# A change to a kernel

A Trainium2 kernel in raw Bass. Each change is traced through the code before it is run; then its result is given, and at the end why.

## The inputs

From the reference program:

~~~python
D_MODEL = 1024
BATCH = 1
SEQ = 256
DEPTH = 2
CTX_LEN = 256
GRID_W = 64
N_MOD = 9
NORM_EPS = 1e-6
D_FF = 2816
ATTN_HEADS = 8
ATTN_KV_HEADS = 2
ATTN_GROUP = ATTN_HEADS // ATTN_KV_HEADS
ATTN_HEAD_DIM = 128
WINDOW = 128
ATTN_BLOCK = 128
ROPE_THETA = 10000.0
GLA_HEADS = 4
GLA_KEY_DIM = 128
GLA_VALUE_DIM = 256
GLA_GATE_RANK = 16
GLA_GATE_TEMP = 16.0
GLA_CHUNK = 64
ATTN_Q_W = ATTN_HEADS * ATTN_HEAD_DIM
ATTN_KV_W = ATTN_KV_HEADS * ATTN_HEAD_DIM
GLA_K_W = GLA_HEADS * GLA_KEY_DIM
GLA_V_W = GLA_HEADS * GLA_VALUE_DIM
CTX_SIDE_COLS = (ATTN_KV_W, ATTN_KV_W, GLA_K_W, GLA_V_W, GLA_GATE_RANK, GLA_GATE_RANK)
QUERY_SIDE_COLS = (ATTN_Q_W, GLA_K_W, GLA_V_W, D_MODEL, D_MODEL)
N_CTX_SIDE = sum(CTX_SIDE_COLS)
IN_COLS = N_CTX_SIDE + sum(QUERY_SIDE_COLS)
kernel_name = 'hybrid_flow_backbone_block'
_drawn_inputs = setup_inputs
def setup_inputs(seed: int = 0) -> dict:
    key = jax.random.key(seed)
    ks = jax.random.split(key, 24)
    f32 = jnp.float32
    def nrm(k, shape, scale):
        return jax.random.normal(k, shape, f32) * scale
    return {
        'x': nrm(ks[0], (BATCH, SEQ, D_MODEL), 1.0),
        'c': nrm(ks[1], (BATCH, D_MODEL), 1.0),
        'ctx': nrm(ks[2], (BATCH, CTX_LEN, D_MODEL), 1.0),
        'c_ctx': nrm(ks[3], (D_MODEL,), 1.0),
        'w_mod': nrm(ks[4], (DEPTH, D_MODEL, N_MOD * D_MODEL), 0.5 * D_MODEL ** -0.5),
        'b_mod': nrm(ks[5], (DEPTH, N_MOD * D_MODEL), 0.02),
        'norm_w': 1.0 + nrm(ks[6], (DEPTH, 3, D_MODEL), 0.02),
        'ffn1_w13': nrm(ks[7], (DEPTH, D_MODEL, 2 * D_FF), D_MODEL ** -0.5),
        'ffn1_w2': nrm(ks[8], (DEPTH, D_FF, D_MODEL), D_FF ** -0.5),
        'ffn2_w13': nrm(ks[9], (DEPTH, D_MODEL, 2 * D_FF), D_MODEL ** -0.5),
        'ffn2_w2': nrm(ks[10], (DEPTH, D_FF, D_MODEL), D_FF ** -0.5),
        'w_in': nrm(ks[11], (DEPTH, D_MODEL, IN_COLS), D_MODEL ** -0.5),
        'q_norm_w': 1.0 + nrm(ks[12], (DEPTH, ATTN_HEAD_DIM), 0.02),
        'k_norm_w': 1.0 + nrm(ks[13], (DEPTH, ATTN_HEAD_DIM), 0.02),
        'attn_sink': nrm(ks[14], (DEPTH, ATTN_HEADS), 0.5),
        'gla_gate_w_fwd': nrm(ks[15], (DEPTH, GLA_GATE_RANK, GLA_K_W), GLA_GATE_RANK ** -0.5),
        'gla_gate_b_fwd': nrm(ks[16], (DEPTH, GLA_K_W), 0.1),
        'gla_gate_w_bwd': nrm(ks[17], (DEPTH, GLA_GATE_RANK, GLA_K_W), GLA_GATE_RANK ** -0.5),
        'gla_gate_b_bwd': nrm(ks[18], (DEPTH, GLA_K_W), 0.1),
        'gla_norm_w': 1.0 + nrm(ks[19], (DEPTH, GLA_VALUE_DIM), 0.02),
        'w_branch_attn': nrm(ks[20], (DEPTH, ATTN_Q_W, D_MODEL), ATTN_Q_W ** -0.5),
        'w_branch_gla': nrm(ks[21], (DEPTH, GLA_V_W, D_MODEL), GLA_V_W ** -0.5),
        'w_out': nrm(ks[22], (DEPTH, D_MODEL, D_MODEL), D_MODEL ** -0.5),
    }
def setup_inputs(seed=0):
    import zlib
    import numpy as np
    out = dict(_drawn_inputs(seed))
    spreads = {}
    factors = {'norm_w': 6.308,
     'q_norm_w': 8.0,
     'k_norm_w': 8.0,
     'attn_sink': 8.0,
     'gla_gate_w_fwd': 2.927,
     'gla_gate_b_fwd': 8.0,
     'gla_gate_w_bwd': 2.771,
     'gla_gate_b_bwd': 8.0,
     'gla_norm_w': 8.0}
    for name, (base, spread) in spreads.items():
        noise = np.random.default_rng([zlib.crc32(name.encode()), seed]).standard_normal(out[name].shape)
        drawn = base * np.exp(spread * noise) if base else spread * noise
        out[name] = jnp.asarray(drawn.astype(out[name].dtype))
    for name, factor in factors.items():
        out[name] = (out[name] * factor).astype(out[name].dtype)
    return out
~~~

## The kernel

This version passes the check below. Parts that the changes do not touch are left out, as marked.

~~~python
from contextlib import ExitStack
import numpy as np
import concourse.bass as bass
import concourse.mybir as mybir
F32 = mybir.dt.float32
F32R = mybir.dt.float32r
U8 = mybir.dt.uint8
ALU = mybir.AluOpType
ACT = mybir.ActivationFunctionType
AX = mybir.AxisListType
P = 128
D = 1024
LN_EXP = "natural_log_exp_and_others"
KT = D // P
S = 256
T2 = 2 * S
NTB = T2 // P
DEPTH = 2
N_MOD = 9
EPS = 1e-6
D_FF = 2816
# ... lines 22 to 31 left out
UW = 256
UN = KT * UW
# ... lines 34 to 62 left out
START = schedule()
# ... lines 64 to 80 left out
def hybrid_backbone(nc, a, out):
    ctx = ExitStack()
    with ctx:
        def sb(name, shape, dt=F32, stack=ctx):
            return stack.enter_context(nc.sbuf_tensor(name, shape, dt))
        def sem(name):
            return ctx.enter_context(nc.semaphore(name))
        PS = ctx.enter_context(nc.psum_tensor("PS", [P, 8, 512], F32))
        xT = sb("xT", [P, KT, T2])
        hH = sb("hH", [P, KT, T2], F32R)
        hL = sb("hL", [P, KT, T2], F32R)
        raw = sb("raw", [P, 2, UN])
        WH = sb("WH", [P, 2, UN], F32R)
        WL = sb("WL", [P, 2, UN], F32R)
# ... lines 95 to 102 left out
        ident = sb("ident", [P, P])
# ... lines 104 to 121 left out
        with ExitStack() as r:
            xin = sb("xin", [P, NTB, D], stack=r)
            rows = sb("rows", [P, 4, P], stack=r)
# ... lines 125 to 132 left out
        with ExitStack() as r:
# ... lines 134 to 148 left out
            with ExitStack() as r2:
# ... lines 150 to 155 left out
                with ExitStack() as r3:
                    lrT = sb("lrT", [P, T2], F32R, stack=r3)
                    gkq = sb("gkq", [P, 2, 2, T2], stack=r3)
                    gvn = sb("gvn", [P, NTB, DV], stack=r3)
# ... lines 160 to 165 left out
                    st = sb("st", [P, 6, DV], stack=r3)
                    dec = sb("dec", [P, 2, NTB], stack=r3)
        const_in = sem("const_in")
# ... lines 169 to 174 stand in the diff
        gw_zero = sem("gw_zero")
        gw_hi = sem("gw_hi")
        gw_lo = sem("gw_lo")
# ... lines 178 to 180 left out
        raw_in = [sem("raw_in0"), sem("raw_in1")]
        hi_ready = sem("hi_ready")
        lo_ready = sem("lo_ready")
        half_done = sem("half_done")
        y_done = sem("y_done")
        out_half = sem("out_half")
        vec_t = sem("vec_t")
        vec_ready = sem("vec_ready")
        cond_silu = sem("cond_silu")
# ... lines 190 to 202 left out
        x_t = sem("x_t")
        x_ready = sem("x_ready")
# ... lines 205 to 211 left out
        sq_done = sem("sq_done")
# ... lines 213 to 218 left out
        h_hi = sem("h_hi")
        h_ready = sem("h_ready")
# ... lines 221 to 223 left out
        gate_in = [sem("gate_in0"), sem("gate_in1")]
# ... lines 225 to 242 left out
        ident_in = sem("ident_in")
# ... lines 244 to 296 left out
        w13_d = [a[w][l].rearrange("(k p) c -> p k c", p=P) for l in range(DEPTH) for w in ("ffn1_w13", "ffn2_w13")]
# ... lines 298 to 301 left out
        def half(t, par, e, rows):
            if rows:
                return t[:, par, e * UN // 2:(e + 1) * UN // 2]
            return t[:, par, :].rearrange("p (k e c) -> p e k c", k=KT, e=2)[:, e]
# ... lines 306 to 343 left out
            return t[:, par, :].rearrange("p (k c) -> p k c", k=KT)[:, :, 2 * RANK * at:2 * RANK * (at + count)]
        def conditions(v):
            return range(1 if v >= X_ONLY else 2)
# ... lines 347 to 353 stand in the diff
        def norm_tokens(n):
            return T2 if n < 5 else S
        def halves(n):
            cs = range(norm_tokens(n) // S)
            return [(kt, c) for kt in range(FULL[n]) for c in cs] + [(kt, c) for c in cs for kt in range(FULL[n], KT)]
        def half_at(n, kt, c):
            return sum(len(halves(m)) for m in range(n)) + halves(n).index((kt, c)) + 1
        def adds_c(n):
            return (ADDED - 1) * (n - n // 3)
# ... lines 363 to 368 stand in the diff
            l, j = divmod(n, 3)
            u = START[("attn_proj", l)] if j == 1 else START[("ffn_in", 2 * l + j // 2)]
            return u, u + 1
        PAIR_OF = {START[("ffn_in", k)] + f: (f % 2, GROUPS * k + f // 2 + 1) for k in range(2 * DEPTH) for f in range(FT)}
# ... lines 373 to 382 stand in the diff
                dst = raw[:, n % 2, :].rearrange("p (k c) -> p k c", k=shape)
                sp.dma_start(dst, view).then_inc(raw_in[n % 2], 16)
            def load_pair(n, f, view):
                if n >= 2:
                    sp.wait_ge(lo_ready, 2 * n - 2)
                dst = raw[:, n % 2, :].rearrange("p (k e c) -> p e k c", k=KT, e=2)
                sp.dma_start(dst[:, 0], view[:, :, f * P:(f + 1) * P]).then_inc(raw_in[n % 2], 16)
                sp.dma_start(dst[:, 1], view[:, :, D_FF + f * P:D_FF + (f + 1) * P]).then_inc(gate_in[f % 2], 16)
            def load_first(kt, part):
                src = a["w_mod"][0][kt * P:(kt + 1) * P, 0:MW].rearrange("p (v e c) -> p e v c", v=2, e=2)[:, part]
                sp.dma_start(first_view(kt, part), src).then_inc(mfirst_in[part][kt], 16)
            def load_mod(p):
                (l, j), kt = divmod(FIRST_MODS + p // KT, N_MOD), p % KT
                if p == KT * (MODS_IN_FFN[1][0] - FIRST_MODS):
                    sp.wait_ge(br_done, 2 * KT)
                if p == KT * (LAST_MOD - FIRST_MODS):
                    sp.wait_ge(br_done, 4 * KT)
                if p < 2:
                    sp.wait_ge(mod_mm, p + 1)
# ... lines 402 to 413 stand in the diff
            for dst, name in ((swap, "c_swap"), (ropeC, "c_cos"), (ropeS, "c_sin"), (amask, "c_amask")):
                sp.dma_start(dst[:], a[name]).then_inc(const_in, 16)
            def load_gates(l):
                sp.wait_ge(gw_zero, l + 1)
                sp.dma_start(gw_raw[0:RANK, 0, :], a["gla_gate_w_fwd"][l]).then_inc(gw_in, 16)
                sp.dma_start(gw_raw[RANK:2 * RANK, 1, :], a["gla_gate_w_bwd"][l]).then_inc(gw_in, 16)
            for k in range(2 * DEPTH):
                l = k // 2
                if k % 2 == 1:
                    n = START[("attn_proj", l)]
                    cols = [COL["av"], COL["ak"]] + [COL["aq"] + j * UW for j in range(4)]
# ... lines 425 to 434 left out
                    sp.wait_ge(lo_ready, 2 * n - 2)
                    sp.dma_start(low_rank(raw, n % 2), win_d[l][:, :, COL["lr"]:COL["lr"] + 2 * RANK]).then_inc(raw_in[n % 2], 16)
# ... lines 437 to 459 left out
                for f in range(FT + 2):
# ... lines 461 to 465 left out
                    if k == 3 and f == 3:
                        sp.wait_ge(m_ready, DEPTH * KT)
# ... lines 468 to 474 left out
            for b in range(4):
                tok, own = b // 2, slice(b % 2 * 512, (b % 2 + 1) * 512)
                sp.wait_ge(out_ready, b + 1)
                sp.dma_start(out[0][tok * P:(tok + 1) * P, own], xout[:, tok, own]).then_inc(out_in_dram, 16)
            sp.wait_ge(out_in_dram, 16 * 4)
        @block.gpsimd
        def _(pool):
# ... lines 482 to 484 left out
            def diffs(l, q):
# ... lines 486 to 493 left out
                for v, m in enumerate(LEVELS):
# ... lines 495 to 506 left out
                    nc.gpsimd.tensor_tensor(ov[:, 1, :, 0, :], bv[:, 1, :, 0, :], bm, ALU.subtract).then_inc(lv_diff, 1)
# ... lines 508 to 514 left out
            for l in range(DEPTH):
# ... lines 516 to 518 left out
                nc.gpsimd.memset(gw_raw[:], 0.0).then_inc(gw_zero, 1)
                add_squares(3 * l + 1)
                for h in range(GH):
# ... lines 522 to 527 stand in the diff
            act.dma_start(rows[0:48, 3, :], a["norm_w"].rearrange("l j (r p) -> (l j r) p", p=P)).then_inc(rows_in, 16)
            for at, name in ((Q_NORM, "q_norm_w"), (K_NORM, "k_norm_w"), (BIAS_F, "gla_gate_b_fwd"),
                             (BIAS_B, "gla_gate_b_bwd"), (GLA_NORM, "gla_norm_w")):
                src = a[name].rearrange("l (r p) -> (l r) p", p=P)
                act.dma_start(rows[64 + at:64 + at + src.shape[0], 3, :], src).then_inc(rows_in, 16)
            def prep(n, rows=False, only=None):
                if n >= N_UNITS:
                    return
                act.wait_ge(raw_in[n % 2], (n // 2 + 1) * 16)
                if n >= 2:
                    act.wait_ge(half_done, 2 * n - 2)
                for e in range(2) if only is None else (only,):
                    if e and n in PAIR_OF:
# ... lines 541 to 547 stand in the diff
            act.wait_ge(eps_ready, 1)
            def square(n, kt, c=None):
                a0, a1 = (0, norm_tokens(n)) if c is None else (c * S, (c + 1) * S)
                act.wait_ge(x_ready, half_at(n, kt, a1 // S - 1))
                nc.scalar.activation(sq[:, kt, a0:a1], xT[:, kt, a0:a1], ACT.Square).then_inc(sq_done, (a1 - a0) // S)
            def norm(n):
                l, j = divmod(n, 3)
# ... lines 555 to 562 stand in the diff
                    if j != 2:
                        for kt in range(WAIT_C[n]):
                            square(n, kt, 1)
                def log(c):
                    own = slice(c * S, (c + 1) * S)
                    act.wait_ge(ss_done, 2 * n + c + 1)
                    nc.scalar.activation(rstd[:, own], PS[:, sum_bank(n, c), own], ACT.Ln, bias=epsc[:, 0:1], scale=1.0 / D).then_inc(ln_done, 1)
                def root(c):
                    own = slice(c * S, (c + 1) * S)
                    act.wait_ge(ln_done, 2 * n + c + 1)
                    nc.scalar.activation(rstd[:, own], rstd[:, own], ACT.Exp, scale=-0.5).then_inc(rstd_done, 1)
                def high(kt, c):
                    own = slice(c * S, (c + 1) * S)
                    shift = mod[:, (N_MOD * l + 3 * j) * KT + kt, c:c + 1]
                    if n == 0:
                        act.wait_ge(xn_done, first_at(kt, c))
                        nc.scalar.copy(hH[:, kt, own], sq[:, kt, own]).then_inc(h_hi, 1)
                        return
                    act.wait_ge(xn_done, norm_at(n, kt, c))
# ... lines 582 to 596 stand in the diff
                    return
                for kt in range(KT):
                    high(kt, 0)
                    if n and two and kt == 0:
                        square(n, WAIT_C[n], 1)
# ... lines 602 to 604 left out
                if n:
                    prep(second, only=0)
                    for kt in range(WAIT_C[n] + 1, KT):
                        square(n, kt, 1)
# ... lines 609 to 613 left out
            def ffn(k):
# ... lines 615 to 617 left out
                for i in range(GROUPS):
# ... lines 619 to 621 left out
                    act.wait_ge(half_done, 2 * (u + 1))
# ... lines 623 to 626 left out
                    if k == 3 and i in (1, 2):
                        act.wait_ge(out_t, i)
                        nc.scalar.copy(x_tok[i - 1], PS[:, 2 + 2 * i:4 + 2 * i, :].rearrange("p a (b c) -> p (a b) c", b=2)).then_inc(xtok_done, 1)
                    act.wait_ge(half_done, 2 * (u + 2))
                    nc.scalar.activation(sg[:, 1, 0:T], PS[:, 1, 0:T], ACT.Silu).then_inc(silu_done, 1)
                    act.wait_ge(gated_b, g + 1)
                    nc.scalar.copy(hidH[:, 2 * i:2 * i + 2, 0:T], sg[:, :, 0:T]).then_inc(hid_hi, 1)
# ... lines 634 to 638 left out
            def attn_proj(l):
                n = START[("attn_proj", l)]
                act.wait_ge(half_done, 2 * (n + 1))
                for b in (0, 2):
                    nc.scalar.copy(vH[:, b:b + 2, :], PS[:, 2 * b:2 * b + 2, 0:UW]).then_inc(v_hi, 1)
                def squares(j):
                    act.wait_ge(half_done, 2 * (n + j + 1))
# ... lines 646 to 658 left out
                def split(j):
                    for e, (t, T) in enumerate(qk_tiles(l, j)):
                        act.wait_ge(qk_rot, t + 1)
                        dst = kH[:, e, 0:T] if j == 1 else actH[:, 2 * (j - 2) + e, 0:T]
                        nc.scalar.copy(dst, qn[:, e, 0:T]).then_inc(qk_hi, 1)
# ... lines 664 to 684 left out
            def exps(l, i):
                A0, (kv, qb) = set0[l], SETS[l][i]
                k0, nkb = keys(qb)
# ... lines 688 to 695 left out
            def attention(l):
# ... lines 697 to 707 left out
                for i, (kv, qb) in enumerate(sets):
                    k0, nkb = keys(qb)
# ... lines 710 to 772 left out
            def gla_head(l, h, n):
# ... lines 774 to 847 left out
                act.wait_ge(half_done, 2 * (n + 4))
# ... lines 849 to 859 left out
            def gla(l):
# ... lines 861 to 863 left out
                for pr in range(2):
                    for z in range(2):
# ... lines 866 to 874 left out
                        act.wait_ge(half_done, 2 * (u + 1))
# ... lines 876 to 903 left out
        def _(dve):
            def prep(n, rows=False, only=None):
                if n >= N_UNITS:
                    return
                for e in range(2) if only is None else (only,):
# ... lines 909 to 923 stand in the diff
                if first and p:
                    dve.wait_ge(mod_turned, p // KT)
# ... lines 926 to 959 left out
            def first_scaled(c, k0, k1):
                own = slice(c * S, (c + 1) * S)
                dve.wait_ge(ss_done, c + 1)
                dve.wait_ge(rstd_done, c + 1)
                for kt in range(k0, k1):
                    nc.vector.tensor_tensor(sq[:, kt, own], xT[:, kt, own], rstd[:, own], ALU.mult).then_inc(xr_done, 1)
            def first_norm(c, part):
                own = slice(c * S, (c + 1) * S)
                dve.wait_ge(coef_ready, part + 1)
                dve.wait_ge(xr_done, FIRST_SCALED[part][c])
# ... lines 970 to 972 left out
                def low(kt):
                    dve.wait_ge(h_hi, first_at(kt, c))
# ... lines 975 to 983 stand in the diff
                if v > FIRST_MODS:
                    dve.wait_ge(mod_sum, v - FIRST_MODS)
# ... lines 986 to 991 left out
            def mod_columns(v):
                dve.wait_ge(mod_sum, v - 1)
                own = slice(KT * v, KT * (v + 1))
                for g in range(P // 32):
                    lanes = slice(32 * g, 32 * g + 32)
                    if v >= X_ONLY:
                        total = PS[lanes, 5, 0:32].rearrange("p (k g) -> p k g", g=4)[:, :, g].unsqueeze(2).to_broadcast([32, KT, 2])
                    else:
# ... lines 1000 to 1019 stand in the diff
                return mod[:, (N_MOD * l + j) * KT:(N_MOD * l + j + 1) * KT, :]
            def norm_coefs(n):
                l, j = divmod(n, 3)
# ... lines 1023 to 1025 left out
            def norm(n):
# ... lines 1027 to 1029 left out
                def scaled(kt, c):
                    own = slice(c * S, (c + 1) * S)
                    nc.vector.scalar_tensor_tensor(sq[:, kt, own], xT[:, kt, own], coefA[:, kt, c:c + 1], rstd[:, own],
                                                   ALU.mult, ALU.mult).then_inc(xn_done, 1)
                def low(kt, c):
                    own = slice(c * S, (c + 1) * S)
                    dve.wait_ge(h_hi, norm_at(n, kt, c))
                    nc.vector.scalar_tensor_tensor(hL[:, kt, own], sq[:, kt, own], shift[:, kt, c:c + 1],
                                                   hH[:, kt, own].bitcast(F32), ALU.add, ALU.subtract).then_inc(h_ready, 1)
# ... lines 1039 to 1065 left out
            def residual(n, kt, c):
                m = n - 1
                dve.wait_ge(coefg_ready, n)
                if m % 3 == 1:
                    u = START[("out", m // 3)]
                    if kt < FULL[n] or norm_tokens(n) == S:
                        dve.wait_ge(half_done, 2 * u + kt + 1)
                    elif (kt, c) == halves(n)[-1]:
                        dve.wait_ge(half_done, 2 * u + KT)
                    else:
                        dve.wait_ge(out_half, 2 * c + kt - FULL[n] + 1)
                else:
                    k = 2 * (m // 3) + m % 3 // 2
                    at = kt if kt < FULL[n] else kt + c * (KT - FULL[n])
                    if (kt, c) == halves(n)[-1]:
                        dve.wait_ge(half_done, 2 * START[("ffn_out", k)] + 2 * GROUPS)
                    else:
                        dve.wait_ge(y_done, (2 * KT - FULL[1] - 1) * k + at + 1)
                own = slice(c * S, (c + 1) * S)
                nc.vector.scalar_tensor_tensor(xT[:, kt, own], PS[:, kt, own], coefG[:, kt, c:c + 1], xT[:, kt, own],
                                               ALU.mult, ALU.add).then_inc(x_ready, 1)
# ... lines 1087 to 1095 left out
                n, steps, ends = START[("ffn_in", k)], mod_steps(k), mod_ends(k)
# ... lines 1097 to 1144 left out
            def attn_proj(l):
# ... lines 1146 to 1172 left out
                def low(j):
                    for e, (t, T) in enumerate(qk_tiles(l, j)):
                        dve.wait_ge(qk_hi, t + 1)
                        hi = kH[:, e, 0:T] if j == 1 else actH[:, 2 * (j - 2) + e, 0:T]
                        lo = kL[:, e, 0:T] if j == 1 else actL[:, 2 * (j - 2) + e, 0:T]
# ... lines 1178 to 1200 left out
            def maxima(l, i):
                A0, (kv, qb) = set0[l], SETS[l][i]
                k0, nkb = keys(qb)
# ... lines 1204 to 1219 left out
            def scale(l, i):
                A0, (kv, qb) = set0[l], SETS[l][i]
                k0, nkb = keys(qb)
# ... lines 1223 to 1232 left out
            def attention(l):
# ... lines 1234 to 1245 left out
                for i, (kv, qb) in enumerate(sets):
                    k0, nkb = keys(qb)
# ... lines 1248 to 1491 left out
        def _(pe):
            mm = nc.tensor.matmul
            def mm3(o, wh, wl, ah, al, start, stop, rest=False):
                mm(o, wh, ah, start=start, stop=False, skip_group_check=rest)
                mm(o, wh, al, start=False, stop=False, skip_group_check=rest)
                return mm(o, wl, ah, start=False, stop=stop, skip_group_check=rest)
            def weights(par):
                return (WH[:, par, :].rearrange("p (k c) -> p k c", k=KT), WL[:, par, :].rearrange("p (k c) -> p k c", k=KT))
            def unit_cols(n, bank, rh, rl, T, tiles=2, step=1, between=None):
                wh, wl = weights(n % 2)
                for m in range(tiles):
# ... lines 1503 to 1514 left out
                    ins.then_inc(half_done, 3 - tiles)
                    if between and m == 0 and tiles == 2:
                        between.pop(0)()
            def tile_cols(n, m, bank, rh, rl, T, k0=0, k1=KT):
                wh, wl = weights(n % 2)
                cols, o = slice(m * P, (m + 1) * P), PS[:, bank, 0:T]
                if k0 == 0:
                    pe.wait_ge(hi_ready, 2 * n + m + 1)
# ... lines 1523 to 1525 left out
                if k0 == 0:
                    pe.wait_ge(lo_ready, 2 * n + m + 1)
                for kt in range(k0, k1):
                    ins = mm(o, wl[:, kt, cols], rh[:, kt, 0:T], start=False, stop=kt == KT - 1)
                if k1 == KT:
                    ins.then_inc(half_done, 1)
            def cols_high(n, kt, c, bank, step=1):
                wh, wl = weights(n % 2)
# ... lines 1534 to 1538 left out
            def cols_low(n, kt, c, end, bank, step=1):
                wh, own = weights(n % 2)[0], slice(c * S, (c + 1) * S)
                for m in range(2):
                    ins = mm(PS[:, bank + m * step, own], wh[:, kt, m * P:(m + 1) * P], hL[:, kt, own], start=False, stop=kt == KT - 1)
                    if end:
                        ins.then_inc(half_done, 1)
            def rows_high(n, kt, c):
                wh, wl = weights(n % 2)
# ... lines 1547 to 1550 left out
            def rows_low(n, kt, c, end):
                wh = weights(n % 2)[0]
                for b in (2 * c, 2 * c + 1):
                    ins = mm(PS[:, (0, 1, 4, 5)[b], 0:UW], hL[:, kt, b * P:(b + 1) * P], wh[:, kt, :], start=False, stop=kt == KT - 1)
                if end:
                    ins.then_inc(half_done, 2)
            def first_two(norm, high, low, bank, way):
                n, cs = next_units(norm)[0], norm_tokens(norm) // S
                wh, wl = weights((n + 1) % 2)
                pe.wait_ge(lo_ready, 2 * n + 2)
                for c in range(cs):
                    own = slice(c * S, (c + 1) * S)
                    for kt in range(KT):
                        pe.wait_ge(h_hi, norm_at(norm, kt, c))
                        high(n, kt, c)
                        if kt:
                            pe.wait_ge(h_ready, norm_at(norm, kt - 1, c))
                            low(n, kt - 1, c, False)
                    pe.wait_ge(h_ready, norm_at(norm, KT - 1, c))
                    low(n, KT - 1, c, c == cs - 1)
                    for m in range(2):
                        cols, o = slice(m * P, (m + 1) * P), PS[:, bank + m * way, own]
                        pe.wait_ge(hi_ready, 2 * n + 2 + m + 1)
                        for kt in range(KT):
                            mm(o, wh[:, kt, cols], hH[:, kt, own], start=kt == 0, stop=False)
                            mm(o, wh[:, kt, cols], hL[:, kt, own], start=False, stop=False)
                        pe.wait_ge(lo_ready, 2 * n + 2 + m + 1)
                        for kt in range(KT):
                            ins = mm(o, wl[:, kt, cols], hH[:, kt, own], start=False, stop=kt == KT - 1)
                        if c == cs - 1:
# ... lines 1581 to 1643 stand in the diff
                for b in range(NTB):
                    o = PS[:, bank + b // 2, b % 2 * UW:b % 2 * UW + UW]
                    for kt in range(KT):
                        mm(o, hH[:, kt, b * P:(b + 1) * P], wh[:, kt, :], start=kt == 0, stop=False)
                        mm(o, hL[:, kt, b * P:(b + 1) * P], wh[:, kt, :], start=False, stop=False)
                    if b == 0:
                        pe.wait_ge(lo_ready, 2 * n + 2)
                    for kt in range(KT):
                        ins = mm(o, hH[:, kt, b * P:(b + 1) * P], wl[:, kt, :], start=False, stop=kt == KT - 1)
                    if between and b < NTB - 1:
                        between.pop(0)()
                ins.then_inc(half_done, 2)
# ... lines 1656 to 1666 left out
            def first_turn(part):
                if part == 0:
                    pe.wait_ge(first_row, 1)
                else:
                    pe.wait_ge(mod_row, 1)
                    pe.wait_ge(mod_done, 1)
                for q in (2 * part, 2 * part + 1):
                    ins = nc.tensor.transpose(PS[:, 5, q * P:(q + 1) * P], mrow[:, q * P:(q + 1) * P], ident[:])
                ins.then_inc(mod_t if part else first_t, 1)
# ... lines 1676 to 1684 left out
                for e in range(2):
                    ins = mm(PS[:, 4 + e, :], ones[:], mod_sums(0)[:, e * 512:(e + 1) * 512], start=True, stop=True)
                ins.then_inc(mod_sum, 1)
# ... lines 1688 to 1706 stand in the diff
                    pe.wait_ge(x_ready, half_at(n, sum_bank(n, c), norm_tokens(n) // S - 1))
                few = (KT - 2, KT - 1, 0) if c else (0, KT - 2, KT - 1)
                first, last = (0, KT - 1) if tiles else (few[0], few[-1])
                for kt in tiles or few:
                    if n and kt == 0 and c and FULL[n] == 0:
# ... lines 1712 to 1714 left out
                    else:
                        pe.wait_ge(sq_done, half_at(n, kt, c))
                    ins = mm(PS[:, sum_bank(n, c), own], ones[:], sq[:, kt, own], start=kt == first, stop=kt == last)
# ... lines 1718 to 1729 stand in the diff
                T, g0 = tokens(k), GROUPS * k
                n, ends = START[("ffn_in", k)], mod_ends(k)
                if k == 0:
# ... lines 1733 to 1744 left out
                def down(g, e, m, a0=0, a1=T):
                    f = 2 * g + e
                    wh = WH[:, (n + g) % 2, :].rearrange("p (k c) -> p k c", k=2)
                    wl = WL[:, (n + g) % 2, :].rearrange("p (k c) -> p k c", k=2)
                    return mm3(PS[:, m, a0:a1], wh[:, e, m * P:(m + 1) * P], wl[:, e, m * P:(m + 1) * P],
                               hidH[:, f, a0:a1], hidL[:, f, a0:a1], f == 0, f == FT - 1, a0 > 0)
                def down_rows(g, e, b):
                    f, tok, own = 2 * g + e, slice(b // 2 * P, (b // 2 + 1) * P), slice(b % 2 * 512, (b % 2 + 1) * 512)
                    wh = WH[:, (n + g) % 2, :].rearrange("p (k c) -> p k c", k=2)[:, e, own]
                    wl = WL[:, (n + g) % 2, :].rearrange("p (k c) -> p k c", k=2)[:, e, own]
# ... lines 1755 to 1757 left out
                if k == 3:
                    pe.wait_ge(mod_done, MODS)
                    for g in range(GROUPS - 1):
                        pe.wait_ge(hid_lo, g0 + g + 1)
                        for e in range(2):
                            pe.wait_ge(lo_ready, 2 * (n + g) + e + 1)
                            for b in range(4):
                                ins = down_rows(g, e, b)
                            ins.then_inc(half_done, 1)
                    g = GROUPS - 1
                    pe.wait_ge(hid_lo, g0 + g + 1)
                    pe.wait_ge(lo_ready, 2 * (n + g) + 2)
# ... lines 1770 to 1775 left out
                for e in range(2):
                    pe.wait_ge(lo_ready, 2 * n + e + 1)
# ... lines 1778 to 1791 left out
                ins.then_inc(half_done, 2)
# ... lines 1793 to 1820 left out
            def scores(l, i):
                A0, (kv, qb) = set0[l], SETS[l][i]
                k0, nkb = keys(qb)
# ... lines 1824 to 1872 left out
            def attention(l):
# ... lines 1874 to 1881 left out
                def values(i, blocks):
                    kv, qb = sets[i]
                    k0, nkb = keys(qb)
# ... lines 1885 to 1922 left out
            def rank_cols(l, k0, k1):
                n = START[("gla_proj", l)]
                both, wh = low_rank(WH, n % 2, 0, 2), low_rank(WH, n % 2)
# ... lines 1926 to 2066 left out
            def out_proj(l):
                T = qtokens(l)
                n = START[("out", l)]
                wh, wl = weights(n % 2)
# ... lines 2071 to 2105 left out
                wh, wl = weights(u % 2)
# ... lines 2107 to 2132 left out
def shape_constants():
    p = np.arange(P)
    tok = np.arange(S)
    half, quarter = P // 2, P // 4
# ... lines 2137 to 2161 left out
~~~

## The check

Each version is built for the chip and then run in the instruction-level simulator with its race detector on. The run must end, and the outputs must be finite and agree with the reference within bounds. A version can fail by a data race, a semaphore race, a deadlock, NaN or inf, wrong values, a read of memory that it has not written, or a refusal by the build. The simulator fills memory that was never written with NaN and refuses most reads of bytes that still belong to an earlier tile.

## Change 1, to the kernel above

~~~diff
--- before.py
+++ after.py
@@ -169,6 +169,11 @@
         ones_in = sem("ones_in")
         mfirst_in = [[sem(f"mfirst_in{e}{i}") for i in range(KT)] for e in range(2)]
         x_in = sem("x_in")
+        ctx_in = sem("ctx_in")
+        cond_in = sem("cond_in")
+        cond_t = sem("cond_t")
+        first_hi = sem("first_hi")
+        first_lo = sem("first_lo")
         rows_in = sem("rows_in")
         sink_in = sem("sink_in")
         gw_in = sem("gw_in")
@@ -347,7 +352,7 @@
         def mod_sums(c):
             return mraw[:, 1, c * D:(c + 1) * D]
         ADDED = 6
-        FULL = [KT, 0, 6, 0, 0, 0, 0]
+        FULL = [0, 0, 6, 0, 0, 0, 0]
         WAIT_C = [None, 4, 6, 4, 4, None]
         def sum_bank(n, c):
             return (6 if n == 0 else 4) if c else 0
@@ -363,6 +368,10 @@
         def norm_at(n, kt, c):
             return KT * (2 * n + c) + kt + 1
         HALF = KT // 2
+        def first_raw(u, e, kh):
+            return raw[:, e, :].rearrange("p (k f c) -> p f k c", k=KT, f=2)[:, u, kh * HALF:(kh + 1) * HALF]
+        def first_cols(t, u, e, kh):
+            return half(t, u, e, False)[:, kh * HALF:(kh + 1) * HALF]
         def first_at(kt, c):
             return KT * (kt // HALF) + HALF * c + kt % HALF + 1
         def next_units(n):
@@ -373,10 +382,8 @@
         block = ctx.enter_context(nc.Block())
         @block.sync
         def _(sp):
-            sp.dma_start(rows[0:16, 2, :], a["cond_rows"]).then_inc(rows_in, 16)
-            sp.dma_start(ident[:], a["c_ident"]).then_inc(ident_in, 16)
             sp.dma_start(xin[:, 0:2, :], a["x"][0].rearrange("(t p) d -> p t d", p=P)).then_inc(x_in, 16)
-            sp.dma_start(xin[:, 2:4, :], a["ctx"][0].rearrange("(t p) d -> p t d", p=P)).then_inc(x_in, 16)
+            sp.dma_start(xin[:, 2:4, :], a["ctx"][0].rearrange("(t p) d -> p t d", p=P)).then_inc(ctx_in, 16)
             def load(n, view, shape=KT):
                 if n >= 2:
                     sp.wait_ge(lo_ready, 2 * n - 2)
@@ -402,12 +409,16 @@
                 else:
                     sp.wait_ge(mod_acc, 2 * (p - 1))
                 sp.dma_start(mod_buf(p), a["w_mod"][l][kt * P:(kt + 1) * P, j * D:(j + 1) * D]).then_inc(mraw_in[p % 2], 16)
+            def load_first_weights(kh):
+                for e, landed in ((0, raw_in[kh]), (1, gate_in[kh])):
+                    dst = raw[:, e, :].rearrange("p (k c) -> p k c", k=KT)[:, kh * HALF:(kh + 1) * HALF]
+                    sp.dma_start(dst, w13_d[0][:, kh * HALF:(kh + 1) * HALF, e * D_FF:e * D_FF + UW]).then_inc(landed, 16)
             for kt in range(KT):
                 load_first(kt, 0)
-            for f in range(2):
-                load_pair(START[("ffn_in", 0)] + f, f, w13_d[0])
+            load_first_weights(0)
             for kt in range(KT):
                 load_first(kt, 1)
+            load_first_weights(1)
             sp.dma_start(lmask_f[:], a["c_lmask"]).then_inc(lmask_in, 16)
             sp.dma_start(fold[:], a["c_fold"]).then_inc(fold_in, 16)
             sp.dma_start(negsink[:], a["attn_sink"].rearrange("l h -> (l h)").partition_broadcast(P)).then_inc(sink_in, 16)
@@ -522,6 +533,8 @@
                     diffs(l, GH * l + h)
         @block.scalar
         def _(act):
+            act.dma_start(ident[:], a["c_ident"]).then_inc(ident_in, 16)
+            act.dma_start(rows[0:16, 2, :], a["cond_rows"]).then_inc(cond_in, 16)
             act.dma_start(ones[:], a["c_ones"]).then_inc(ones_in, 16)
             act.dma_start(rows[0:72, 0, :], a["b_mod"][0].rearrange("(r p) -> r p", p=P)).then_inc(rows_in, 16)
             act.dma_start(rows[0:72, 1, :], a["b_mod"][1].rearrange("(r p) -> r p", p=P)).then_inc(rows_in, 16)
@@ -541,7 +554,7 @@
                         f, count = PAIR_OF[n]
                         act.wait_ge(gate_in[f], 16 * count)
                     nc.scalar.copy(half(WH, n % 2, e, rows), half(raw, n % 2, e, rows)).then_inc(hi_ready, 1)
-            act.wait_ge(vec_t, 3)
+            act.wait_ge(cond_t, 1)
             act.wait_ge(cst_zero, 1)
             nc.scalar.activation(cst[:, :, 0:2].rearrange("p k c -> p c k"), PS[:, 7, 0:16].rearrange("p (c k) -> p c k", c=2),
                                  ACT.Silu).then_inc(cond_silu, 1)
@@ -555,8 +568,9 @@
                 second, two = next_units(n)[1], norm_tokens(n) == T2
                 nc.scalar.preload_act_table_set(LN_EXP)
                 if n == 0:
-                    for kt in range(KT):
-                        square(n, kt)
+                    for c in range(2):
+                        for kt in range(KT):
+                            square(n, kt, c)
                 else:
                     for kt in range(KT - 2 if j == 2 else 0, KT):
                         square(n, kt, 0)
@@ -582,15 +596,23 @@
                     nc.scalar.activation(hH[:, kt, own], sq[:, kt, own], ACT.Identity, bias=shift).then_inc(h_hi, 1)
                 log(0)
                 root(0)
+                def first_cast(u, e, kh):
+                    act.wait_ge(gate_in[kh] if e else raw_in[kh], 16)
+                    nc.scalar.copy(first_cols(WH, u, e, kh), first_raw(u, e, kh)).then_inc(hi_ready if kh else first_hi, 1)
                 if n == 0:
-                    prep(0)
+                    for u in range(2):
+                        first_cast(u, 0, 0)
                     for kt in range(HALF):
                         high(kt, 0)
-                    prep(1)
+                    for u in range(2):
+                        first_cast(u, 1, 0)
                     log(1)
                     root(1)
                     for kt in range(HALF):
                         high(kt, 1)
+                    for e in range(2):
+                        for u in range(2):
+                            first_cast(u, e, 1)
                     for c in range(2):
                         for kt in range(HALF, KT):
                             high(kt, c)
@@ -909,15 +931,17 @@
                     dve.wait_ge(hi_ready, 2 * n + e + 1)
                     nc.vector.tensor_tensor(half(WL, n % 2, e, rows), half(raw, n % 2, e, rows),
                                             half(WH, n % 2, e, rows).bitcast(F32), ALU.subtract).then_inc(lo_ready, 1)
+            for c in range(2):
+                own = slice(c * S, (c + 1) * S)
+                for kt in range(KT):
+                    dve.wait_ge(x_t, c * KT + kt + 1)
+                    nc.vector.tensor_copy(xT[:, kt, own], PS[:, kt, own]).then_inc(x_ready, 1)
             dve.wait_ge(vec_t, 1)
             nc.vector.tensor_copy(bmodT[:, 0:72], PS[:, 5, 0:72])
             nc.vector.tensor_copy(bmodT[:, 72:144], PS[:, 5, 128:200])
             dve.wait_ge(vec_t, 2)
             nc.vector.tensor_copy(nwT[:], PS[:, 6, 0:48])
             nc.vector.tensor_copy(vecT[:], PS[:, 6, 64:88]).then_inc(vec_ready, 1)
-            for kt in range(KT):
-                dve.wait_ge(x_t, kt + 1)
-                nc.vector.tensor_copy(xT[:, kt, :], PS[:, kt, :]).then_inc(x_ready, 2)
             def mod_part(p):
                 first = p % KT == 0
                 dve.wait_ge(mraw_in[p % 2], 16 * (p // 2 + 1))
@@ -975,9 +999,15 @@
                     nc.vector.tensor_tensor(hL[:, kt, own], sq[:, kt, own], hH[:, kt, own].bitcast(F32), ALU.subtract).then_inc(h_ready, 1)
                 for kt in range(part * HALF, (part + 1) * HALF):
                     whole(kt)
+                if part == c == 0:
+                    first_rest(1, 0, 0)
                 for kt in range(part * HALF, (part + 1) * HALF):
                     low(kt)
-            FIRST_SCALED = [[KT, KT + HALF], [2 * KT, 2 * KT]]
+            def first_rest(u, e, kh):
+                dve.wait_ge(hi_ready if kh else first_hi, 2 * e + u + 1)
+                nc.vector.tensor_tensor(first_cols(WL, u, e, kh), first_raw(u, e, kh), first_cols(WH, u, e, kh).bitcast(F32),
+                                        ALU.subtract).then_inc(lo_ready if kh else first_lo, 1)
+            FIRST_SCALED = [[HALF, KT], [KT + HALF, 2 * KT]]
             def mod_fold(v):
                 n = 32 * len(conditions(v))
                 dve.wait_ge(mod_acc, 2 * KT * (v - 1))
@@ -1000,20 +1030,25 @@
                         total = PS[lanes, 5, 0:64].rearrange("p (c k g) -> p k c g", c=2, g=4)[:, :, :, g]
                     ins = nc.vector.tensor_tensor(mod[lanes, own, :], total, bmodT[lanes, own].unsqueeze(2).to_broadcast([32, KT, 2]), ALU.add)
                 ins.then_inc(mod_done, 1)
-            first_scaled(0, 0, KT)
+            first_scaled(0, 0, HALF)
             first_rows(0)
-            prep(0, only=0)
+            first_rest(0, 0, 0)
             first_columns(0)
             first_coefs(0)
             first_norm(0, 0)
-            prep(0, only=1)
-            prep(1)
+            first_rest(0, 1, 0)
+            first_rest(1, 1, 0)
             first_scaled(1, 0, HALF)
             first_norm(1, 0)
-            first_scaled(1, HALF, KT)
+            for c in range(2):
+                first_scaled(c, HALF, KT)
+            first_rest(0, 0, 1)
+            first_rest(1, 0, 1)
             first_rows(1)
             first_columns(1)
             first_coefs(1)
+            first_rest(0, 1, 1)
+            first_rest(1, 1, 1)
             for c in range(2):
                 first_norm(c, 1)
             def modcol(l, j):
@@ -1581,63 +1616,40 @@
                             ins.then_inc(half_done, 1)
                         elif norm and m == 0:
                             sums(norm, 1)
-            def first_tile(part, c, u, m, k0=0, k1=HALF):
-                wh, wl = weights(u)
-                own, o = slice(c * S, (c + 1) * S), PS[:, 2 + u - 2 * m, c * S:(c + 1) * S]
-                if part == c == k0 == 0:
-                    pe.wait_ge(lo_ready, 2 * u + m + 1)
-                for kt in range(part * HALF + k0, part * HALF + k1):
-                    if u == m == 0:
-                        pe.wait_ge(h_ready, first_at(kt, c))
-                    ins = mm3(o, wh[:, kt, m * P:(m + 1) * P], wl[:, kt, m * P:(m + 1) * P],
-                              hH[:, kt, own], hL[:, kt, own], kt == 0 and c == 0, kt == KT - 1, c > 0)
+            def first_group(part, c, tiles, between=None):
+                kts = range(part * HALF, (part + 1) * HALF)
+                hi, lo = (hi_ready, lo_ready) if part else (first_hi, first_lo)
+                def sweep(u, m, w, h, start=False, stop=False):
+                    own = slice(c * S, (c + 1) * S)
+                    for kt in kts:
+                        pe.wait_ge(h_ready if h is hL else h_hi, first_at(kt, c))
+                        ins = mm(PS[:, 2 + u - 2 * m, own], weights(u)[w][:, kt, m * P:(m + 1) * P], h[:, kt, own],
+                                 start=start and kt == 0, stop=stop and kt == KT - 1, skip_group_check=c > 0)
+                    return ins
+                for u, m in tiles:
+                    pe.wait_ge(hi, 2 * m + u + 1)
+                    sweep(u, m, 0, hH, start=c == 0)
+                if between:
+                    between()
+                for u, m in tiles:
+                    pe.wait_ge(lo, 2 * m + u + 1)
+                    sweep(u, m, 1, hH)
+                for u, m in tiles:
+                    ins = sweep(u, m, 0, hL, stop=True)
                 if part and c:
-                    ins.then_inc(half_done, 1)
-            def first_pair(part, c, u):
-                wh, wl = weights(u)
-                own, kts = slice(c * S, (c + 1) * S), range(part * HALF, (part + 1) * HALF)
-                def product(m, kt, w, h, start=False, stop=False):
-                    return mm(PS[:, 2 + u - 2 * m, own], w[:, kt, m * P:(m + 1) * P], h[:, kt, own], start=start, stop=stop,
-                              skip_group_check=c > 0)
-                for m in range(2):
-                    if part == c == 0:
-                        pe.wait_ge(hi_ready, 2 * u + m + 1)
-                    for kt in kts:
-                        if u == m == 0:
-                            pe.wait_ge(h_hi, first_at(kt, c))
-                        product(m, kt, wh, hH, kt == 0 and c == 0)
-                if part == c == 0:
-                    pe.wait_ge(lo_ready, 2 * u + 1)
-                for kt in kts:
-                    product(0, kt, wl, hH)
-                for m in range(2):
-                    for kt in kts:
-                        if u == m == 0:
-                            pe.wait_ge(h_ready, first_at(kt, c))
-                        ins = product(m, kt, wh, hL, stop=m == 0 and kt == KT - 1)
-                    if part and c and m == 0:
-                        ins.then_inc(half_done, 1)
-                if part == c == 0:
-                    pe.wait_ge(lo_ready, 2 * u + 2)
-                for kt in kts:
-                    ins = product(1, kt, wl, hH, stop=kt == KT - 1)
-                if part and c:
-                    ins.then_inc(half_done, 1)
+                    ins.then_inc(half_done, 2)
             def first_units():
-                for u in range(2):
-                    first_pair(0, 0, u)
-                first_pair(0, 1, 0)
+                first_group(0, 0, [(0, 0), (1, 0)])
+                first_group(0, 0, [(0, 1), (1, 1)])
                 for kt in range(HALF):
                     first_piece(kt, 1)
-                first_tile(0, 1, 1, 0)
+                first_group(0, 1, [(0, 0), (1, 0)])
                 for kt in range(HALF, KT):
                     first_piece(kt, 1)
-                first_tile(0, 1, 1, 1, 0, 2)
-                first_turn(1)
-                first_tile(0, 1, 1, 1, 2, HALF)
+                first_group(0, 1, [(0, 1), (1, 1)], between=lambda: first_turn(1))
                 for c in range(2):
                     for u in range(2):
-                        first_pair(1, c, u)
+                        first_group(1, c, [(u, 0), (u, 1)])
             def unit_rows(n, bank, between=None):
                 pe.wait_ge(hi_ready, 2 * n + 2)
                 wh, wl = weights(n % 2)
@@ -1688,19 +1700,18 @@
             def nothing():
                 pass
             pe.wait_ge(ident_in, 16)
-            pe.wait_ge(rows_in, 16 * 9)
-            nc.tensor.transpose(PS[:, 5, 0:72], rows[0:72, 0, :], ident[0:72, 0:72])
-            nc.tensor.transpose(PS[:, 5, 128:200], rows[0:72, 1, :], ident[0:72, 0:72]).then_inc(vec_t, 1)
-            nc.tensor.transpose(PS[:, 6, 0:48], rows[0:48, 3, :], ident[0:48, 0:48])
-            nc.tensor.transpose(PS[:, 6, 64:88], rows[64:88, 3, :], ident[64:88, 64:88]).then_inc(vec_t, 1)
-            nc.tensor.transpose(PS[:, 7, 0:16], rows[0:16, 2, :], ident[0:16, 0:16]).then_inc(vec_t, 1)
-            pe.wait_ge(x_in, 32)
-            pe.wait_ge(vec_ready, 1)
-            pe.wait_ge(cond_silu, 1)
-            for kt in range(KT):
-                for t in range(NTB):
-                    ins = nc.tensor.transpose(PS[:, kt, t * P:(t + 1) * P], xin[:, t, kt * P:(kt + 1) * P], ident[:])
-                ins.then_inc(x_t, 1)
+            pe.wait_ge(cond_in, 16)
+            nc.tensor.transpose(PS[:, 7, 0:16], rows[0:16, 2, :], ident[0:16, 0:16]).then_inc(cond_t, 1)
+            for c in range(2):
+                pe.wait_ge(ctx_in if c else x_in, 16)
+                for kt in range(KT):
+                    if c == 0 and kt == KT - 1:
+                        pe.wait_ge(cond_silu, 1)
+                    if c:
+                        pe.wait_ge(x_ready, kt + 1)
+                    for t in (2 * c, 2 * c + 1):
+                        ins = nc.tensor.transpose(PS[:, kt, t * P:(t + 1) * P], xin[:, t, kt * P:(kt + 1) * P], ident[:])
+                    ins.then_inc(x_t, 1)
             def sums(n, c, tiles=None):
                 own = slice(c * S, (c + 1) * S)
                 if n:
@@ -1718,12 +1729,17 @@
                 if kt == last:
                     ins.then_inc(ss_done, 1)
             pe.wait_ge(ones_in, 16)
-            pe.wait_ge(x_ready, 2)
             sums(0, 0, range(KT))
             pe.wait_ge(x_ready, 2 * KT)
+            pe.wait_ge(rows_in, 16 * 8)
+            nc.tensor.transpose(PS[:, 5, 0:72], rows[0:72, 0, :], ident[0:72, 0:72])
+            nc.tensor.transpose(PS[:, 5, 128:200], rows[0:72, 1, :], ident[0:72, 0:72]).then_inc(vec_t, 1)
+            nc.tensor.transpose(PS[:, 6, 0:48], rows[0:48, 3, :], ident[0:48, 0:48])
+            nc.tensor.transpose(PS[:, 6, 64:88], rows[64:88, 3, :], ident[64:88, 64:88]).then_inc(vec_t, 1)
             for kt in range(KT):
                 first_piece(kt, 0)
             sums(0, 1, range(2))
+            pe.wait_ge(vec_ready, 1)
             first_turn(0)
             sums(0, 1, range(2, KT))
             def ffn(k):
~~~

### Trace

1. The hunks in order.
   - Semaphores ctx_in, cond_in, cond_t, first_hi and first_lo are added.
   - `FULL[0]` goes from KT to 0.
   - Views `first_raw` and `first_cols` are added over raw, WH and WL.
   - SP: the cond and ident loads leave, ctx gets its own semaphore, and the first two weight units load by k-half (`load_first_weights`).
   - ACT: gains the ident and cond loads, waits on cond_t, squares by token half, and casts by quarter (`first_cast`).
   - DVE: the x copies go by half and come before the bmodT/nwT/vecT copies; `first_rest` replaces `prep`; FIRST_SCALED is reordered.
   - PE: `first_group` replaces `first_tile` and `first_pair`; x transposes go by half; row transposes move behind `sums(0, 0, ...)`; `pe.wait_ge(x_ready, 2)` is removed; the wait on vec_ready moves to just before `first_turn(0)`.

2. Do the new views hold the right weights? The load writes `raw[:, e, :]` as 8 × 256, rows kh*4 to kh*4+4, from columns e*2816 to e*2816+256. `first_raw(u, e, kh)` splits each 256 into f=2 of 128, so u picks columns u*128, which is what `load_pair` took for f = u. `first_cols` gives [128, 4, 128] inside unit u, half e. Both copy operands are [128, 4, 128]. The layouts agree.

3. Do the counts of raw_in, gate_in, hi_ready and lo_ready still fit later users? Each of raw_in[0], raw_in[1], gate_in[0] and gate_in[1] receives 16, as with the two pairs. hi_ready and lo_ready get four increments each from kh=1, and first_hi and first_lo four each from kh=0.
   - Unit 2's load waits lo_ready 2. DVE's lo_ready order is (u,e) = (0,0), (1,0), (0,1), (1,1), so 2 means that both users of `raw[:, 0]` are through; the kh=0 uses came earlier on DVE.
   - Unit 3 waits for 4, which frees `raw[:, 1]`.
   - `prep(2)` on ACT waits half_done 2, given by `first_group(1, 1, [(0,0),(0,1)])`, the last reader of unit 0.

4. Do the casts match the waits? ACT's first_hi order is (0,0), (1,0), (0,1), (1,1), and PE waits `2 * m + u + 1`: 1, 2, 3, 4. DVE's `first_rest` waits `2 * e + u + 1`, the same numbers. DVE's first_lo order is `first_rest(0,0,0)`, then (1,0,0) inside `first_norm(0,0)`, then (0,1,0) and (1,1,0): again 1 to 4. The kh=1 order is alike.

5. Can the start deadlock? The first PE group needs h_hi and first_hi 1 and 2, then first_lo 1 and 2. ACT runs the e=0 casts, then `high(kt, 0)`, which needs DVE's xn_done. DVE's `first_rest(0,0,0)` needs first_hi 1 only. In `first_norm(0,0)` the `whole` calls come first, then `first_rest(1,0,0)` needing first_hi 2, already given before `high`, then `low`. FIRST_SCALED: DVE scales (c0, first 4) = 4, (c1, first 4) = 8, (c0, last) = 12, (c1, last) = 16, and the table is [[4, 8], [12, 16]]. No cycle shows.

6. Does `half_at(0, kt, c)` follow the new order? With FULL[0] = 0, `halves(0)` is c=0 kt 0–7, then c=1 kt 0–7, so the value is 8c + kt + 1. DVE increments x_ready in that order by 1, and ACT's squares give sq_done likewise. The length stays 16, so later norms keep their base. The old increments by 2 also made 16.

7. Rows and conditions: rows_in now collects b_mod twice, norm_w and five names, 8 in all; PE waits 16*8. The cond rows have cond_in 16, and ident has ident_in. The x transposes of c=0 reach bank 7 at kt=7 behind `pe.wait_ge(cond_silu, 1)`, so ACT's read of `PS[:, 7, 0:16]` is over. Moving the rows transposes later prolongs the life of `rows`; which tensors later share its bytes is left out.

8. PSUM during the x transposes. For c=1 PE waits `x_ready >= kt + 1` before writing `PS[:, kt, 256:512]`, so DVE's c=0 copy of that bank is complete. At kt=0 it waits 1, at kt=4 it waits 5, at kt=7 it waits 8. In each bank, the second write follows the first read.

9. What follows on PE is `pe.wait_ge(ones_in, 16)` and `sums(0, 0, range(KT))`, writing `PS[:, 0, 0:256]`, since sum_bank(0, 0) is 0. Is DVE through with bank 0? DVE still has `tensor_copy(xT[:, 0, 256:512], PS[:, 0, 256:512])`, which gives x_ready 9.
   - The largest x_ready that PE has waited for is 8.
   - The kt=0 matmul waits sq_done 1, from `square(0, 0, 0)`, which waited only x_ready 1. Even kt=7 needs sq_done 8, hence x_ready 8.
   - `pe.wait_ge(x_ready, 2 * KT)` stands after these sums.
   - Before the change, `square(0, 0)` covered both halves and the removed wait asked for x_ready 2, so bank 0 was wholly read. Now nothing orders DVE's second read of bank 0 before PE's write.

10. Could the timing keep them apart anyway? PE's last wait is released by x_ready 8, the same event after which DVE proceeds to the c=1 copy of bank 0. PE has only two 128-column transposes left before the matmul, while DVE reads 256 fp32 from PSUM, about (120 + 256) / 0.96 ≈ 390 ns. An overlap is likely. The columns are disjoint, but the Trainium skill's page on PSUM states that a TensorE write and a VectorE read in one bank and quadrant collide, disjoint columns included, and that the hardware does not arbitrate.

11. Is there a second such place? After the rows transposes DVE reads `PS[:, 6, 0:48]` and `PS[:, 6, 64:88]`, ending with vec_ready 1. PE runs `first_piece` eight times and then `sums(0, 1, range(2))` into `PS[:, 6, 256:512]` before `pe.wait_ge(vec_ready, 1)`. The sq_done values 9 and 10 say nothing of DVE's bank 6 reads. The pieces wait on loads according to left-out lines, so an overlap in time is less likely, yet no printed wait orders the pair. Bank 5 is better off: `first_turn(0)` comes behind vec_ready. The bank that `first_piece` writes is left out.

12. `first_group` on values: per tile it adds wh·hH, wl·hH and wh·hL. start is set only at kt=0, c=0, part 0; stop falls on the last hL matmul. Banks are 2 and 3 for m=0, and 0 and 1 for m=1. At c=1 the first matmul has no start, so it relies on bits cleared in those banks by the c=0 start, and overwrites. Bank 0's sum was read by `log(0)` before any h existed. The sums come out right.

13. Weighing: layouts, counts and arithmetic close. The fault met first is bank 0, PE's sums against DVE's copy of the second half with x_ready 9 never awaited; bank 6 comes next. The bytes are disjoint, so the doubt is whether the check counts by bank; the kernel's own guards at `first_turn(1)` (mod_done) and at the c=1 transposes protect whole banks. The forecast is a PSUM bank conflict reported as a data race.

Verdict before the run: it fails with a data race (chance of passing: 32 in 100).

### Result

The version failed with a data race.

~~~text
PsumBankConflict: PSUM bank conflict (core 0): PE WRITE(PS) and the earlier DVE READ(PS) both use PSUM bank 0, partitions 0-31, and nothing orders them: the earlier instruction is DVE instruction #9 and engine PE is only synchronized with DVE instructions through #8.
Prior Instruction I-3937 : DVE TensorCopy wait:S[x_t]>=9 out=[dt.float32@xT_set+256:[[4096, 128], [1, 256]]] in=[dt.float32@PS_set+256:[[4096, 128], [1, 256]]]  update:S[x_ready]++1
Current Instruction I-7938 :  PE Matmult wait:S[sq_done]>=1 out=[dt.float32@PS_set:[[4096, 128], [1, 256]]] in=[dt.float32@sq_set:[[4096, 128], [1, 256]], dt.float32@ones_set:[[128, 128], [1, 128]]] start_tensor_calc=True stop_tensor_calc=False tile_size=(128, 128) tile_position=(0, 0) 
~~~

## Trying a fix

Step 9 found it: PE's sq_done 1 matmul writes bank 0, synchronized only through DVE #8, while DVE #9, the x_t 9 copy, reads it. PE needs x_ready 9. Step 11's bank 6 slip needs vec_ready earlier; before first_piece also covers its left-out bank.

~~~diff
--- before.py
+++ after.py
@@ -1730,4 +1730,5 @@
                     ins.then_inc(ss_done, 1)
             pe.wait_ge(ones_in, 16)
+            pe.wait_ge(x_ready, KT + 1)
             sums(0, 0, range(KT))
             pe.wait_ge(x_ready, 2 * KT)
@@ -1737,8 +1738,8 @@
             nc.tensor.transpose(PS[:, 6, 0:48], rows[0:48, 3, :], ident[0:48, 0:48])
             nc.tensor.transpose(PS[:, 6, 64:88], rows[64:88, 3, :], ident[64:88, 64:88]).then_inc(vec_t, 1)
+            pe.wait_ge(vec_ready, 1)
             for kt in range(KT):
                 first_piece(kt, 0)
             sums(0, 1, range(2))
-            pe.wait_ge(vec_ready, 1)
             first_turn(0)
             sums(0, 1, range(2, KT))
~~~

x_ready 9 comes after DVE's last read of bank 0, and its x transpose is already issued, so the wait cannot block. vec_ready needs only vec_t 2, issued just before, and orders both bank 5 and bank 6 reads before later writes. No count changes. The remaining risk is a hidden second fault: the longer life of rows, or first_piece now standing before the c=1 group, where left-out lines decide. A pass is likelier than not. Chance of passing: 76 in 100.

The patched version passed the check.

The pass confirms that x_ready 9 orders the bank 0 pair and that no second fault stops the check; the patched version was not run on a chip. It cures the fault. The vec_ready move, which no run tested alone, orders the bank 6 pair. Placing it before the eight `first_piece(kt, 0)` calls rests on a guess at left-out lines: it also orders those calls after DVE's bmodT, nwT and vecT copies, which the bank 6 pair does not need. The added wait on x_ready 9 can hold PE until DVE's copy is done; what it cannot do is deadlock.

## Why change 1 failed

The rule comes from the Trainium skill's PSUM page: two engines may not touch one bank and 32-partition quadrant unordered, disjoint columns included.

In the passing kernel one copy read the whole bank and raised x_ready by 2. Both `square(0, 0)` (through `half_at` = 2) and `pe.wait_ge(x_ready, 2)` followed it.

A chip would be exposed too: an overlap can corrupt the read. Whether the two do overlap on a chip was not tested.

The trace in hindsight. The forecast was right, and step 9 decided it.

The result settles step 13's doubt whether the check counts by bank: the two accesses use disjoint columns and were refused. Step 10's overlap in time is an estimate, not run, and it leaves out PE's waits on ones_in and sq_done, which stand between the transposes and the matmul.

Step 11's second fault agrees with the printed code, though the body of `first_piece` is left out. The message does not name that pair. The patched version lacks it, since vec_ready is awaited before those sums.

Step 7 on the lifetime of `rows`, and step 11 on `first_piece`, rested on left-out lines; the patched version passed with the transposes of `rows` and the pieces in the order that the change gave them.

To carry over. When a PSUM copy is split into halves that signal separately, check that the next access by another engine to that bank and quadrant, read or write, is ordered after the last half's copy, by its own wait or through a chain of waits, even if it touches only the columns of the first half.
